# A change to a kernel

A Trainium2 kernel in raw Bass. Each change is traced through the code before it is run; then its result is given, and at the end why.

## The inputs

From the reference program:

~~~python
D_MODEL = 1024
BATCH = 1
SEQ = 512
DEPTH = 2
MIX_WIDTH = D_MODEL
POOL_WIDTH = MIX_WIDTH // 4
POOL_WINDOWS = (2, 4, 8, 16)
POOL_GROUPS = len(POOL_WINDOWS)
POOL_GROUP_DIM = POOL_WIDTH // POOL_GROUPS
HEAD_DIM = 64
ATTN_WIDTH = MIX_WIDTH - POOL_WIDTH
N_HEADS = ATTN_WIDTH // HEAD_DIM
DILATED_PATTERNS = ((128, 1), (512, 4), (2048, 16))
ROPE_THETA = 500000.0
ROPE_DIM = HEAD_DIM // 4
D_FF = 2816
IN_PROJ_WIDTH = POOL_WIDTH + 3 * ATTN_WIDTH
NORM_EPS = 1e-6
MASK_VALUE = -1e30
DEPTH_2 = 1
D_MIX = D_MODEL
D_A = D_MIX // 2
D_B = D_MIX - D_A
H_A = D_A // HEAD_DIM
H_B = D_B // HEAD_DIM
N_KV = 2
GQA = H_B // N_KV
D_KV = N_KV * HEAD_DIM
CHUNK = 128
CMP_BLOCK = 32
CMP_STRIDE = 16
CMP_HIDDEN = 256
SEL_BLOCK = 64
N_SELECT = 16
WINDOW = 512
Q_BLOCK = 128
N_GATES = 3
D_IN = 2 * D_A + D_B + 6 * D_KV + N_GATES * H_B
D_FF_2 = int(math.ceil(8 * D_MODEL / 3 / 256)) * 256
EPS = 1e-6
NEG = -1e30
FORCE = 1e4
_first_inputs = second_inputs
def setup_inputs(seed=0):
    out = dict(first_inputs(seed))
    for name, value in second_inputs(seed + 1).items():
        if name != "x":
            out[name + "_2"] = value
    return out
def setup_inputs(seed=0):
    import zlib
    import numpy as np
    out = dict(_drawn_inputs(seed))
    spreads = {}
    factors = {}
    for name, (base, spread) in spreads.items():
        noise = np.random.default_rng([zlib.crc32(name.encode()), seed]).standard_normal(out[name].shape)
        drawn = base * np.exp(spread * noise) if base else spread * noise
        out[name] = __import__('jax').numpy.asarray(drawn.astype(out[name].dtype))
    for name, factor in factors.items():
        out[name] = (out[name] * factor).astype(out[name].dtype)
    return out
~~~

## The kernel

This version passes the check below. Parts that the changes do not touch are left out, as marked.

~~~python
from contextlib import ExitStack
import numpy as np
import concourse.bass as bass
from concourse import mybir
F32 = mybir.dt.float32
F32R = mybir.dt.float32r
I32 = mybir.dt.int32
ALU = mybir.AluOpType
ACT = mybir.ActivationFunctionType
P = 128
T = 512
D = 1024
# ... lines 13 to 15 left out
FT = DFF // P
NQ = T // P
HD = 64
# ... lines 19 to 24 left out
PAD = 8
POOL_OPS = 2 + 10
# ... lines 27 to 35 left out
U_FFN = 3 * FT
U_PROJ = 2 + 3 * PAIRS
U_OUT = KT
U_LAYER = 2 * U_FFN + U_PROJ + U_OUT
U_PROJ2 = 18
U_BLOCK2 = DEPTH * U_LAYER
U_ALL = U_BLOCK2 + U_PROJ2 + U_OUT + U_FFN
# ... lines 43 to 57 left out
    seen = (16 * np.arange(NCMP)[None, None, :] + 31) <= tq
# ... lines 59 to 73 left out
def build(nc, d):
    ctx = ExitStack()
    with ctx:
# ... lines 77 to 106 left out
        invcount = sb("invcount", [P, 2, T], at=block1)
        poolw = sb("poolw", [P, DEPTH, 2, HD], at=block1)
        mix1 = ExitStack()
        on = sb("on", [P, T], at=mix1)
# ... lines 111 to 124 left out
        padded = sb("padded", [P, 2, PAD + T + PAD], at=mix1)
        win = sb("win", [P, 2, PAD + T + PAD], at=mix1)
        win16 = sb("win16", [P, PAD + T + PAD], at=mix1)
# ... lines 128 to 214 left out
        hi_split = sem("hi_split")
        split_done = sem("split_done")
# ... lines 217 to 236 left out
        pool_step = sem("pool_step")
        pool_evac = sem("pool_evac")
# ... lines 239 to 254 left out
        zeroed = sem("zeroed")
# ... lines 256 to 285 left out
        hid_done = sem("hid_done")
        cmp_mm = sem("cmp_mm")
        cmp_done = sem("cmp_done")
        v2_mm = sem("v2_mm")
        v2_done = sem("v2_done")
        vn_done = sem("vn_done")
        gt_mm = sem("gt_mm")
        gt_done = sem("gt_done")
        ws_done = sem("ws_done")
        sv_mm = sem("sv_mm")
        sv_add = sem("sv_add")
        a_done = sem("a_done")
        norm_mul = sem("norm_mul")
        mh2_done = sem("mh2_done")
        ml2_done = sem("ml2_done")
        stage_open = sem("stage_open")
        staged = sem("staged")
        s2_done = sem("s2_done")
        turn2 = sem("turn2")
        t2_done = sem("t2_done")
        neg2_done = sem("neg2_done")
        exp2_done = sem("exp2_done")
        rec2_done = sem("rec2_done")
        coef2_done = sem("coef2_done")
        p2_done = sem("p2_done")
        cs_done = sem("cs_done")
        ct_step = sem("ct_step")
        ct_done = sem("ct_done")
        ce_done = sem("ce_done")
        cn_step = sem("cn_step")
        cp_done = sem("cp_done")
        ctr_done = sem("ctr_done")
        cpt_done = sem("cpt_done")
        tr2_done = sem("tr2_done")
        pte2_done = sem("pte2_done")
        pv2_done = sem("pv2_done")
        hi2_done = sem("hi2_done")
        lo2_done = sem("lo2_done")
        o2_done = sem("o2_done")
        fin_done = sem("fin_done")
        N_CONST = 6
        N_CONST2 = 14
        STAGED = 4
        LOW_PARTS = 7
        block = ctx.enter_context(nc.Block())
        @block.sync
        def _(sp):
            def load_pair(pair, e, first):
                if not first:
                    sp.wait_ge(split_done, pair * 2 - 2)
                sp.dma_start(raw[:, e, :, :], d["stream"][pair]).then_inc(raw_in[e], 16)
            load_pair(0, 0, True)
            for part in range(4):
                sp.dma_start(x[:, 2 * part:2 * part + 2, :], d["x"][:, 2 * part:2 * part + 2, :]).then_inc(x_in[part], 16)
            load_pair(1, 1, True)
            with sp.Fori(1, U_BLOCK2 // 4 + 1) as i:
                for e in range(2):
                    load_pair(i * 2 + e, e, False)
            sp.wait_ge(x_done, 7 * 8)
            for dst, name in ((wst, "ws_2"), (causal, "c_causal"), (tri, "c_tri"), (cmpbias, "c_cmpbias"),
                              (cmpseen, "c_cmpseen"), (wg, "wg_2"), (gateb, "gate_b_2"), (vec2, "vec_2"),
                              (poscol, "pos_2"), (w2v, "w2v_2")):
                sp.dma_start(dst[tuple([slice(None)] * len(dst.shape))], d[name]).then_inc(const2_in, 16)
            for half in range(2):
                sp.dma_start(w2k[:, :, HD * half:HD * half + HD], d["w2k_2"]).then_inc(const2_in, 16)
                sp.dma_start(bsb[HD * half:HD * half + HD, :, :],
                             d["bs_2"][half:half + 1].to_broadcast([HD, 4, P])).then_inc(const2_in, 16)
            sp.dma_start(w1[:, :, :], d["w1k_2"]).then_inc(w1k_in, 16)
            for e in range(2):
                load_pair((U_BLOCK2 // 4 + 1) * 2 + e, e, False)
            sp.wait_ge(hid_mm, 1)
            sp.dma_start(w1[:, :, :], d["w1v_2"]).then_inc(w1v_in, 16)
            with sp.Fori(U_BLOCK2 // 4 + 2, U_ALL // 4) as i:
                for e in range(2):
                    load_pair(i * 2 + e, e, False)
            for part in range(4):
                sp.wait_ge(fin_done, 2 * part + 2)
                sp.dma_start(d["out"][:, 2 * part:2 * part + 2, :], x[:, 2 * part:2 * part + 2, :])\
                    .then_inc(out_done[part], 16)
            for part in range(4):
# ... lines 366 to 372 stand in the diff
                        if h == 0:
                            pool.wait_ge(raw_in[e], i * 16 + 16)
                        pool.wait_ge(unit_used, u + 1)
                        nc.gpsimd.nop().then_inc(split_begun, 1)
                        src = raw[:, e, h, :].rearrange("p (k n) -> p k n", k=8)
                        nc.gpsimd.tensor_scalar(wh[:, h, :, :], src, 1.0, 1.0, ALU.mult, ALU.mult)\
                            .then_inc(hi_split, 1)
# ... lines 380 to 392 stand in the diff
        @block.tensor
        def _(pe):
            pe.nop().then_inc(unit_used, 2)
            pe.nop().then_inc(tr_done, 3)
            pe.nop().then_inc(pv_done, 2)
            pe.nop().then_inc(tr2_done, 4)
            pe.nop().then_inc(pv2_done, 2)
            pe.nop().then_inc(ctr_done, 1)
            def split_product(bank, slot, k, rh, rl, start, stop):
                mm = nc.tensor.matmul(bank, wh[:, slot, k, :], rh, start=start, stop=False)
                mm = nc.tensor.matmul(bank, wh[:, slot, k, :], rl, start=False, stop=False)
                return nc.tensor.matmul(bank, wl[:, slot, k, :], rh, start=False, stop=stop)
            def sum_of_sums(prep, bank, sums=rstd):
                pe.wait_ge(ones_in, 16)
                pe.wait_ge(sq_used, prep * 8 + 12)
                nc.tensor.matmul(bank[:, :], ones[:, :], sums[:, :], start=True, stop=True).then_inc(ss_done, 1)
            def first_units(prep, u, banks, sums):
                ready = prep if prep < 8 else prep - 1
                def high(e, k):
                    nc.tensor.matmul(banks[e][:, :], wh[:, e, k, :], xh[:, k, :], start=(k == 0), stop=False)
                    nc.tensor.matmul(banks[e][:, :], wl[:, e, k, :], xh[:, k, :], start=False, stop=False)
                def low(e):
                    for k in range(KT):
                        pe.wait_ge(xl_done, ready * 8 + (k + 1))
                        mm = nc.tensor.matmul(banks[e][:, :], wh[:, e, k, :], xl[:, k, :], start=False,
                                              stop=(k == KT - 1))
                    mm.then_inc(unit_used, 1)
                pe.wait_ge(split_done, u + 1)
                for k in range(KT):
                    pe.wait_ge(xh_done, ready * 8 + (k + 1))
                    high(0, k)
                pe.wait_ge(split_done, u + 2)
                for k in range(4):
                    high(1, k)
                low(0)
                sums()
                for k in range(4, KT):
                    high(1, k)
                low(1)
            def unit_blocks(u, slot, bank, ks, hi=xh, lo=xl):
                for k in ks:
                    if k == 0:
                        pe.wait_ge(split_done, u + 1)
                    mm = split_product(bank[:, :], slot, k, hi[:, k, :], lo[:, k, :], k == 0, k == KT - 1)
                if ks[-1] == KT - 1:
                    mm.then_inc(unit_used, 1)
            def feed_forward(n, prep, ready, u0):
                first_units(ready, u0, B[0:2], lambda: sum_of_sums(prep, B[7]))
                unit_blocks(u0 + 2, 0, B[2], range(KT))
                unit_blocks(u0 + 3, 1, B[3], range(KT))
                with pe.Fori(1, FT // 2) as i:
                    for j in range(4):
                        pe.wait_ge(gu_evac, i * 4 + (n * 2 * FT + (j - 3)))
                        unit_blocks(i * 4 + (u0 + j), j % 2, B[j], range(KT))
                for m in range(KT):
                    if m >= 4:
                        pe.wait_ge(x_done, (ready + 1) * 8 + (m - 3))
                    for f in range(FT):
                        unit, k = divmod(m * FT + f, KT)
                        if m == 0:
                            pe.wait_ge(act_done, f + 1 + n * FT)
                        if k == 0:
                            pe.wait_ge(split_done, unit + 1 + (u0 + 2 * FT))
                        mm = split_product(B[down_bank(m)][:, :], unit % 2, k, acth[:, f, :], actl[:, f, :],
                                           f == 0, f == FT - 1)
                        if k == KT - 1:
                            mm.then_inc(unit_used, 1)
                        elif f == FT - 1:
                            mm.then_inc(acc_done, 1)
            def mixer1(l):
                u0 = l * U_LAYER + U_FFN
                first_units(l * 3 + 1, u0, B[0:2], lambda: sum_of_sums(l * 3 + 1, B[7]))
                unit_blocks(u0 + 2, 0, B[6], range(KT))
                for n, bank in ((3, B[3]), (4, B[4])):
                    unit_blocks(u0 + n, n % 2, bank, range(KT))
                def fill(j, work, count):
                    slot = (1 + j) % 2
                    for n, k in [work.pop(0) for _ in range(count)]:
                        if k == 0:
                            pe.wait_ge(proj_read, l * U_PROJ + (2 if j == 0 and n < 2 else j * 3 + (4 + n)))
# ... lines 473 to 496 left out
                def values(h):
# ... lines 498 to 503 left out
                    for kt in range(NQ):
                        for a in range(2):
                            r = slice(HD * a, HD * (a + 1))
# ... lines 507 to 516 left out
                def pooled_map(t):
                    pe.wait_ge(pool_step, (l + 1) * POOL_OPS)
                    pe.wait_ge(proj_read, (l + 1) * U_PROJ)
                    pe.nop().then_inc(pe_turn, 1)
                    for h in (0, HD):
                        mm = nc.tensor.matmul(B[t][h:h + HD, :], poolw[h:h + HD, l, t, :],
                                              padded[h:h + HD, t, PAD:PAD + T], start=True, stop=True)
# ... lines 524 to 562 left out
            for l in range(DEPTH):
                feed_forward(l * 2, l * 3, l * 3, l * U_LAYER)
                mixer1(l)
                feed_forward(l * 2 + 1, l * 3 + 2, l * 3 + 2, l * U_LAYER + (U_FFN + U_PROJ + U_OUT))
# ... lines 567 to 708 left out
            with pe.Fori(0, NKV) as g:
# ... lines 710 to 747 left out
        def _(act):
# ... lines 749 to 769 left out
            def feed_forward(n):
                with act.Fori(0, FT // 2) as i:
# ... lines 772 to 774 left out
            def high_q(pair, e):
                act.wait_ge(rope_done, pair * 2 + 1)
                for a in range(2):
                    r = slice(HD * a, HD * (a + 1))
# ... lines 779 to 846 left out
            for l in range(DEPTH):
                scaled_parts(l * 3, lambda m: gains[:, l, 0, m:m + 1])
                if l == 0:
                    for dst, name in ((ident, "c_ident"), (gains2, "gains2"), (band, "c_band"),
                                      (invcount, "c_invcount"), (poolw, "poolw"), (poolscale, "poolscale")):
                        act.dma_start(dst[tuple([slice(None)] * len(dst.shape))], d[name]).then_inc(const_in, 16)
# ... lines 853 to 938 left out
            with act.Fori(0, NKV) as g:
# ... lines 940 to 948 left out
                for hd in range(4):
                    r = slice(HD * (hd % 2), HD * (hd % 2 + 1))
# ... lines 951 to 982 left out
        def _(dve):
# ... lines 984 to 990 left out
            def angles():
# ... lines 992 to 1003 left out
                V.tensor_scalar(k[:, :], a[:, :], 1.0 / TURN, MAGIC, ALU.mult, ALU.add).then_inc(tables_done, 1)
                dve.wait_ge(tables_done, 1)
                V.tensor_scalar(k[:, :], k[:, :], -MAGIC, None, ALU.add).then_inc(tables_done, 1)
                for n, c in enumerate((C1, C2, C3)):
                    dve.wait_ge(tables_done, 2 + n)
                    V.scalar_tensor_tensor(a[:, :], k[:, :], -c, a[:, :], ALU.mult, ALU.add).then_inc(tables_done, 1)
# ... lines 1010 to 1012 left out
                V.tensor_scalar(k[:, :], a[:, :], TURN / 4, None, ALU.add).then_inc(trig, 1)
# ... lines 1014 to 1016 left out
                V.tensor_tensor(k[:, :], k[:, :], rstd[:, :], ALU.add).then_inc(trig, 1)
# ... lines 1018 to 1020 left out
                V.tensor_scalar(cos[:, :], cos[:, :], ropecol[:, 1:2], ropecol[:, 2:3], ALU.mult, ALU.add)\
# ... lines 1022 to 1028 left out
            def inverse_rms(prep, number, bank):
                dve.wait_ge(ss_done, number + 1)
                V.tensor_scalar(rstd[:, :], bank[:, :], 1.0 / D, EPS, ALU.mult, ALU.add).then_inc(mean_done, 1)
                invert(rstd, prep)
            def add_squares(at, to, first):
# ... lines 1034 to 1036 left out
                else:
                    dve.wait_ge(sq_used, at + 4 - (to is cos))
                    V.tensor_tensor(to[:, :], to[:, :], square_place(at), ALU.add).then_inc(sq_used, 1)
            def low_part(ready, m, g):
                dve.wait_ge(xh_done, ready * 8 + (m + 1))
                V.scalar_tensor_tensor(xl[:, m, :], x[:, m, :], g, xh[:, m, :].bitcast(F32), ALU.mult, ALU.subtract)\
                    .then_inc(xl_done, 1)
            def update(m, factor, bank, sem_, value):
                dve.wait_ge(sem_, value)
                V.scalar_tensor_tensor(x[:, m, :], B[bank][:, :], factor, x[:, m, :], ALU.mult, ALU.add)\
                    .then_inc(x_done, 1)
            def updates(factor, done, after, bank=lambda m: m):
                for m in range(KT + 1):
                    if m < KT:
                        update(m, factor, bank(m), *done(m))
                    if m > 0:
                        after(m - 1)
            def prepared(prep, ready, g):
                def after(m):
                    low_part(ready, m, g(m))
                    add_squares(prep * 8 + m, rstd, m == 0)
                return after
            def feed_forward(n):
                def evacuate(f, e):
                    if not isinstance(f, int):
                        dve.wait_ge(act_done, f + (n * FT - 1))
                    for j, dst in ((0, gn), (1, un)):
                        dve.wait_ge(unit_used, f * 2 + (ffn_unit[0] + (j + 3)))
                        V.tensor_tensor(dst[:, e, :], B[2 * e + j][:, :], rstd[:, :], ALU.mult)\
                            .then_inc(gu_evac, 1)
                def finish(f, e, at):
                    h, lo = acth[:, at, :], actl[:, at, :]
                    if not isinstance(at, int):
                        h, lo = h.rearrange("p a t -> p (a t)"), lo.rearrange("p a t -> p (a t)")
                    dve.wait_ge(gu_evac, f * 2 + (n * 2 * FT + 2))
                    dve.wait_ge(silu_done, f + (n * FT + 1))
                    V.tensor_tensor(h, gn[:, e, :], un[:, e, :], ALU.mult).then_inc(act_part, 1)
                    V.tensor_tensor(un[:, e, :], gn[:, e, :], un[:, e, :], ALU.mult).then_inc(act_part, 1)
                    dve.wait_ge(act_part, f * 2 + (n * 2 * FT + 2))
                    V.tensor_tensor(lo, un[:, e, :], h.bitcast(F32), ALU.subtract).then_inc(act_done, 1)
                evacuate(0, 0)
                evacuate(1, 1)
                finish(0, 0, 0)
                with dve.Fori(1, FT // 2) as i:
                    evacuate(i * 2, 0)
                    finish(i * 2 - 1, 1, bass.ds(i * 2 - 1, 1))
                    evacuate(i * 2 + 1, 1)
                    finish(i * 2, 0, bass.ds(i * 2, 1))
                finish(FT - 1, 1, FT - 1)
            ffn_unit = [0]
            def down_done(n, u0):
                def done(m):
                    unit, k = divmod(m * FT + FT - 1, KT)
                    if k == KT - 1:
                        return unit_used, u0 + (2 * FT + unit + 3)
                    return acc_done, n * 6 + (m + 1 if m < 3 else m)
                return done
            def mixer1(l):
                u0 = l * U_LAYER + U_FFN
                dve.wait_ge(const_in, 16 * N_CONST)
                V.tensor_tensor(cosr[:, :], cos[:, :], rstd[:, :], ALU.mult).then_inc(pool_step, 1)
                V.tensor_tensor(sinr[:, :], sin[:, :], rstd[:, :], ALU.mult).then_inc(pool_step, 1)
                ps = l * POOL_OPS
                dve.wait_ge(pool_step, ps + 2)
                dve.wait_ge(zeroed, l * 3 + 3)
                def rope(pair, which, u, bank, part=None):
                    n = pair * 2 + which
                    if part != 1:
                        dve.wait_ge(unit_used, u + 3)
                        V.tensor_tensor(ropet[:, 1, :], bank[:, :], cosr[:, :], ALU.mult).then_inc(rope_a, 1)
                    for a in {None: range(4), 0: (0, 1), 1: (2, 3)}[part]:
                        b = a ^ 1
                        V.tensor_tensor(ropet[32 * b:32 * b + 32, 0, :], bank[32 * a:32 * a + 32, :],
                                        sinr[32 * a:32 * a + 32, :], ALU.mult).then_inc(rope_a, 1)
                    if part != 0:
                        dve.wait_ge(rope_a, n * ROPE_READS + ROPE_READS)
                        dve.nop().then_inc(proj_read, 1)
                        V.tensor_tensor(qk[:, which, :], ropet[:, 0, :], ropet[:, 1, :], ALU.add)\
                            .then_inc(rope_done, 1)
                        dve.wait_ge(rope_done, n + 1)
                def low_q(pair, e):
                    dve.wait_ge(qk_hi, pair * 6 + 2)
                    for a in range(2):
                        r, o = slice(HD * a, HD * (a + 1)), slice(HD * (1 - a), HD * (2 - a))
                        V.scalar_tensor_tensor(qs[o, e, a, :], qk[r, 0, :], -SCALE, qs[r, e, a, :].bitcast(F32),
                                               ALU.mult, ALU.subtract).then_inc(qk_lo, 1)
                def low_k(pair, e, a):
                    r = slice(HD * a, HD * (a + 1))
                    dve.wait_ge(qk_hi, pair * 6 + (2 * a + 4))
                    V.tensor_tensor(kl[r, e, a, :], qk[r, 1, :], ks[r, e, a, :].bitcast(F32), ALU.subtract)\
                        .then_inc(qk_lo, 1)
                def v_out(pair, u, bank):
                    dve.wait_ge(unit_used, u + 3)
                    V.tensor_tensor(vraw[:, :], bank[:, :], rstd[:, :], ALU.mult).then_inc(v_evac, 1)
                    dve.wait_ge(v_evac, pair + 1)
                    dve.nop().then_inc(proj_read, 1)
                rope(l * PAIRS, 0, u0, B[0])
                rope(l * PAIRS, 1, u0 + 1, B[1])
                low_q(l * PAIRS, 0)
# ... lines 1136 to 1171 stand in the diff
                                           mh1[:, t, :].bitcast(F32), ALU.mult, ALU.subtract).then_inc(ml_done, 1)
                def reciprocals(j):
                    dve.wait_ge(exp_done, l * STEPS + (8 * j + 8))
                    V.reciprocal(srec[:, :], sden[:, j % 2, :]).then_inc(rec_done, 1)
                def normalise(j):
                    dve.wait_ge(num_done, l * PAIRS + (j + 2))
                    dve.wait_ge(ot_done, l * PAIRS + (j + 1))
                    V.tensor_tensor(on[:, :], on[:, :], B[6][:, :], ALU.mult).then_inc(on_done, 1)
                def low_output(j, done):
                    dve.wait_ge(mh_done, l * 8 + done)
                    V.tensor_tensor(ml1[:, 2 + j, :], on[:, :], mh1[:, 2 + j, :].bitcast(F32), ALU.subtract)\
                        .then_inc(ml_done, 1)
                for j in range(PAIRS):
                    e, more = j % 2, j < PAIRS - 1
                    pair, u = l * PAIRS + (j + 1), u0 + (5 + j * 3)
                    slot = (1 + j) % 2
                    for s in range(8):
                        g = 8 * j + s
                        dve.wait_ge(s_done, l * STEPS + (g + 1))
                        dve.wait_ge(tr_done, l * STEPS + (g + 1))
                        dve.nop().then_inc(dve_turn, 1)
                        off = 384 - P * (s // 2)
                        V.tensor_tensor_reduce(sc[:, g % 3, :], B[(5, 2)[g % 2]][:, :], band[:, off:off + T], 1.0,
                                               3.0e38, ALU.add, ALU.min, smin[:, s:s + 1]).then_inc(t_done, 1)
                        if s == 0:
                            v_out(l * PAIRS + j, u0 + (2 + j * 3 if j == 0 else 4 + j * 3), B[6 if j == 0 else j % 2])
                        if j == 0 and s < 2:
                            pool_out(s)
                        if s == 1 and j > 0:
                            reciprocals(j - 1)
                        if s == 4 and j > 0:
                            normalise(j - 1)
                        if s in (2, 3) and more:
                            rope(pair, 0, u, B[slot], s - 2)
                        if s in (4, 5) and more:
                            rope(pair, 1, u + 1, B[1 - slot], s - 4)
                        if s == 6 and more:
                            low_q(pair, 1 - e)
                            low_k(pair, 1 - e, 0)
                        if s == 7 and more:
# ... lines 1212 to 1221 stand in the diff
                pool_low(1)
                normalise(PAIRS - 1)
                low_output(PAIRS - 1, 8)
            for part in range(4):
                dve.wait_ge(x_in[part], 16)
                dve.nop().then_inc(x_done, 2)
            dve.wait_ge(gains_in, 16)
            first = prepared(0, 0, lambda m: gains[:, 0, 0, m:m + 1])
            for m in range(KT):
                first(m)
            for l in range(DEPTH):
                uf, uo = l * U_LAYER, l * U_LAYER + (U_FFN + U_PROJ)
                inverse_rms(l * 3, l * 3, B[7])
                ffn_unit[0] = uf
                feed_forward(l * 2)
                if l == 0:
                    angles()
                updates(0.5, down_done(l * 2, uf), prepared(l * 3 + 1, l * 3 + 1, lambda m: gains[:, l, 1, m:m + 1]),
                        down_bank)
                inverse_rms(l * 3 + 1, l * 3 + 1, B[7])
                mixer1(l)
                updates(1.0, lambda m: (unit_used, uo + (m + 3)),
                        prepared(l * 3 + 2, l * 3 + 2, lambda m: gains[:, l, 2, m:m + 1]))
                inverse_rms(l * 3 + 2, l * 3 + 2, B[7])
                ffn_unit[0] = uo + U_OUT
                feed_forward(l * 2 + 1)
                if l < DEPTH - 1:
                    updates(0.5, down_done(l * 2 + 1, uo + U_OUT),
                            prepared(l * 3 + 3, l * 3 + 3, lambda m: gains[:, l + 1, 0, m:m + 1]), down_bank)
            V.tensor_tensor(gain12[:, :], gains2[:, 0, :], gains2[:, 1, :], ALU.mult).then_inc(gain12_set, 1)
            dve.wait_ge(gain12_set, 1)
            def twice_normed(m):
                low_part(6, m, gain12[:, m:m + 1])
                add_squares(6 * 8 + 2 * m, rstd, m == 0)
                add_squares(6 * 8 + 2 * m + 1, cos, m == 0)
            updates(0.5, down_done(3, uo + U_OUT), twice_normed, down_bank)
            dve.wait_ge(ss_done, 7)
            V.tensor_scalar(rstd2[:, :], B[0][:, :], 1.0 / D, EPS, ALU.mult, ALU.add).then_inc(both_means, 1)
            dve.wait_ge(ss_done, 8)
            V.tensor_scalar(rstd[:, :], B[1][:, :], 1.0 / D, None, ALU.mult).then_inc(both_means, 1)
            dve.wait_ge(both_means, 2)
            V.scalar_tensor_tensor(rstd[:, :], rstd2[:, :], EPS, rstd[:, :], ALU.mult, ALU.add).then_inc(mean_done, 1)
            dve.wait_ge(mean_done, 7)
            dve.nop().then_inc(mean_done, 1)
            invert(rstd, 6)
            def residual():
                invert(rstd2, 7)
                for m in range(KT):
                    V.scalar_tensor_tensor(x[:, m, :], x[:, m, :], gains2[:, 0, m:m + 1], rstd2[:, :], ALU.mult,
                                           ALU.mult).then_inc(x_done, 1)
                dve.wait_ge(x_done, 8 * 8)
            u0 = U_BLOCK2
            dve.wait_ge(const2_in, 16 * N_CONST2)
            V.tensor_copy(wgh[:, :, :], wg[:, :, :]).then_inc(wg_part, 1)
            dve.wait_ge(wg_part, 1)
            V.tensor_tensor(wgl[:, :, :], wg[:, :, :], wgh[:, :, :].bitcast(F32), ALU.subtract).then_inc(wg_done, 1)
            V.tensor_tensor(wst[:, :, :], wst[:, :, :],
                            causal[:, :].rearrange("p (a n) -> p a n", a=1).to_broadcast([P, 8, P]), ALU.mult)\
                .then_inc(ws_done, 1)
            def bank(n):
                dve.wait_ge(unit_used, u0 + n + 3)
                return B[4 + n % 4]
            def scaled(n, dst, last):
                V.tensor_tensor(dst, bank(n)[:, :], rstd[:, :], ALU.mult).then_inc(last, 1)
            def inverse_rms2(n, b, width):
                dve.wait_ge(ss2_done, n + 1)
                V.tensor_scalar(rstd2[:, :], b[:, :], 1.0 / width, EPS, ALU.mult, ALU.add).then_inc(mean2, 1)
                dve.wait_ge(root2, n + 1)
                V.reciprocal(rstd2[:, :], rstd2[:, :]).then_inc(rstd2_done, 1)
                dve.wait_ge(rstd2_done, n + 1)
            def normalised_v():
                inverse_rms2(0, B[3], 512)
                for t in range(4):
                    dve.wait_ge(sq2_done, t + 1)
                    V.scalar_tensor_tensor(gv[:, t, :], gv[:, t, :], vec2[:, 0, t:t + 1], rstd2[:, :],
                                           ALU.mult, ALU.mult).then_inc(vn_done, 1)
            def gate_sums():
                dve.wait_ge(gate_mm, 1)
                V.tensor_tensor(qall[0:NGATE, 0, :], B[0][0:NGATE, :], rstd[0:NGATE, :], ALU.mult).then_inc(gate_a, 1)
            def gate_columns():
# ... lines 1302 to 1313 left out
            def gated(t):
# ... lines 1315 to 1318 left out
                V.tensor_tensor(svt(t), B[2 * (t % 2)][:, :].rearrange("p (c n) -> p c n", c=NQ),
                                bsb[:, t:t + 1, :].to_broadcast([P, NQ, P]), ALU.add).then_inc(sv_add, 1)
                dve.wait_ge(sv_add, t + 1)
                V.tensor_tensor(gu[:, t, :], gu[:, t, :], shifted[:, t % 2, :], ALU.mult).then_inc(a_done, 1)
            def normed(n, src, base):
# ... lines 1324 to 1326 left out
                for t in range(4):
                    dve.wait_ge(norm_mul, 4 * (n - 1) + t + 1)
                    dve.wait_ge(mh2_done, 4 * (n - 1) + t + 1)
                    V.tensor_tensor(ml2[:, base + t, :], src[:, t, :], mh2[:, base + t, :].bitcast(F32), ALU.subtract)\
                        .then_inc(ml2_done, 1)
            beside = {
# ... lines 1333 to 1337 left out
            for n in range(U_PROJ2):
# ... lines 1339 to 1341 left out
                elif n < 2:
# ... lines 1343 to 1346 left out
                    for kv in range(NKV):
                        r = slice(HD * kv, HD * kv + HD)
# ... lines 1349 to 1352 left out
                    for kv in range(NKV):
                        v = shifted[:, kv, :].rearrange("p (n s two) -> p s n two", s=8, two=2)
                        for half in range(2):
                            V.tensor_tensor(blk[:, which, 8 * half:8 * half + 8, NCMP * kv:NCMP * (kv + 1)],
                                            v[:, :, half:half + NCMP, 0],
                                            poscol[:, which, 8 * half:8 * half + 8]
                                            .rearrange("p (s a) -> p s a", a=1).to_broadcast([P, 8, NCMP]), ALU.add)\
# ... lines 1360 to 1381 left out
                for work in beside.get(n, ()):
# ... lines 1383 to 1388 left out
            def compressed_max(g, hh):
# ... lines 1390 to 1392 left out
                V.tensor_tensor(scc[:, :, :], B[5][:, 0:NQ * (NCMP + 1)].rearrange("p (i n) -> p i n", i=NQ)[:, :, 0:NCMP],
                                cmpbias[:, :, :], ALU.add).then_inc(ct_step, 1)
# ... lines 1395 to 1397 left out
                V.tensor_tensor(scc[:, :, :], scc[:, :, :], wide(cmax[:, :]), ALU.subtract).then_inc(ct_done, 1)
# ... lines 1399 to 1410 left out
            with dve.Fori(0, NKV) as g:
                dve.wait_ge(hi2_done, g * LOW_PARTS + 1)
                V.tensor_tensor(kcl[:, :], kcall[:, bass.ds(g, 1), :].rearrange("p a t -> p (a t)"),
                                kch[:, :].bitcast(F32), ALU.subtract).then_inc(lo2_done, 1)
                for n in range(2):
                    dve.wait_ge(hi2_done, g * LOW_PARTS + (n + 2))
                    V.tensor_tensor(kl2[:, n, :], kdup[:, n, bass.ds(g, 1), :].rearrange("p a t -> p (a t)"),
                                    kh2[:, n, :].bitcast(F32), ALU.subtract).then_inc(lo2_done, 1)
                def low_queries(hd):
                    a = hd % 2
                    r, o = slice(HD * a, HD * (a + 1)), slice(HD * (1 - a), HD * (2 - a))
                    dve.wait_ge(hi2_done, g * LOW_PARTS + (hd + 4))
                    V.tensor_tensor(qs2[o, hd, :], qall[r, bass.ds(g * 2 + hd // 2, 1), :].rearrange("p a t -> p (a t)"),
                                    qs2[r, hd, :].bitcast(F32), ALU.subtract).then_inc(lo2_done, 1)
# ... lines 1425 to 1450 left out
                for s in range(16):
# ... lines 1452 to 1458 left out
                    for c in range(2):
                        V.tensor_tensor_reduce(sc2[:, s % 4, c, 0:n], B[1 + 2 * c + par][:, 0:n], tri[:, off:off + n],
                                               1.0, -3.0e38, ALU.add, ALU.max, smax2[:, par, c:c + 1])\
# ... lines 1462 to 1555 left out
~~~

## The check

Each version is built for the chip and then run in the instruction-level simulator with its race detector on. The run must end, and the outputs must be finite and agree with the reference within bounds. A version can fail by a data race, a semaphore race, a deadlock, NaN or inf, wrong values, a read of memory that it has not written, or a refusal by the build. The simulator fills memory that was never written with NaN and refuses most reads of bytes that still belong to an earlier tile.

## Change 1, to the kernel above

~~~diff
--- before.py
+++ after.py
@@ -366,7 +366,36 @@
                 sp.wait_ge(out_done[part], 16)
         @block.gpsimd
         def _(pool):
-            def split_units(i):
+            E = PAD + T + PAD
+            low, high = slice(0, HD), slice(HD, P)
+            inner = slice(PAD, PAD + T)
+            add, mul, sub = ALU.add, ALU.mult, ALU.subtract
+            pool_ops = [
+                (win[:, :, 1:E], padded[:, :, 0:E - 1], padded[:, :, 1:E], add),
+                (win16[:, PAD - 6:PAD + T + 6], win[:, 1, PAD - 7:PAD + T + 5],
+                 win[:, 1, PAD - 5:PAD + T + 7], add),
+                (win[high, 1, inner], win[high, 0, PAD - 1:PAD + T - 1],
+                 win[high, 0, PAD + 1:PAD + T + 1], add),
+                (win[high, 0, inner], win[high, 1, inner], invcount[high, 0, :], mul),
+                (win[low, 0, inner], win[low, 0, inner], invcount[low, 0, :], mul),
+                (win[:, 1, PAD - 4:PAD + T + 4], win16[:, PAD - 6:PAD + T + 2],
+                 win16[:, PAD - 2:PAD + T + 6], add),
+                (win16[high, inner], win[high, 1, PAD - 4:PAD + T - 4],
+                 win[high, 1, PAD + 4:PAD + T + 4], add),
+                (win[low, 1, inner], win[low, 1, inner], invcount[low, 1, :], mul),
+                (win[high, 1, inner], win16[high, inner], invcount[high, 1, :], mul),
+                (padded[:, :, inner], win[:, :, inner], padded[:, :, inner], sub),
+            ]
+            def pool_op(l, n, u):
+                o, in0, in1, op = pool_ops[n]
+                if n == 0:
+                    pool.wait_ge(pool_evac, l * 2 + 2)
+                    pool.wait_ge(zeroed, l * 3 + 3)
+                pool.wait_ge(split_done, u + 1)
+                pool.wait_ge(pool_step, l * POOL_OPS + (n + 2))
+                nc.gpsimd.tensor_tensor(o, in0, in1, op).then_inc(pool_step, 1)
+                pool.wait_ge(pool_step, l * POOL_OPS + (n + 3))
+            def split_units(i, beside=lambda n, u: None):
                 for e in range(2):
                     for h in range(2):
                         u = i * 4 + (2 * e + h)
@@ -380,13 +409,19 @@
                         pool.wait_ge(hi_split, u + 1)
                         nc.gpsimd.tensor_tensor(wl[:, h, :, :], src, wh[:, h, :, :].bitcast(F32),
                                                 ALU.subtract).then_inc(split_done, 1)
+                        beside(2 * e + h, u)
             with pool.Fori(0, DEPTH) as l:
                 with pool.Fori(0, U_FFN // 4 + 1) as i:
                     split_units(l * (U_LAYER // 4) + i)
                 nc.gpsimd.memset(kl[:, :, :, :].bitcast(F32), 0.0).then_inc(zeroed, 1)
                 nc.gpsimd.memset(padded[:, :, :], 0.0).then_inc(zeroed, 1)
                 nc.gpsimd.memset(win[:, :, :], 0.0).then_inc(zeroed, 1)
-                with pool.Fori(U_FFN // 4 + 1, U_LAYER // 4) as i:
+                split_units(l * (U_LAYER // 4) + (U_FFN // 4 + 1))
+                split_units(l * (U_LAYER // 4) + (U_FFN // 4 + 2), lambda n, u: pool_op(l, n - 1, u) if n else None)
+                for group in range(2):
+                    split_units(l * (U_LAYER // 4) + (U_FFN // 4 + 3 + group), lambda n, u: pool_op(l, 4 * group + n + 3, u)
+                                if 4 * group + n + 3 < len(pool_ops) else None)
+                with pool.Fori(U_FFN // 4 + 5, U_LAYER // 4) as i:
                     split_units(l * (U_LAYER // 4) + i)
             with pool.Fori(U_BLOCK2 // 4, U_ALL // 4) as i:
                 split_units(i)
@@ -1136,36 +1171,12 @@
                 low_k(l * PAIRS, 0, 0)
                 low_k(l * PAIRS, 0, 1)
                 dve.nop().then_inc(dve_turn, 1)
-                E = PAD + T + PAD
-                low, high = slice(0, HD), slice(HD, P)
-                inner = slice(PAD, PAD + T)
-                add, mul, sub = ALU.add, ALU.mult, ALU.subtract
-                pool_ops = [
-                    (2, win[:, :, 1:E], padded[:, :, 0:E - 1], padded[:, :, 1:E], add),
-                    (3, win16[:, PAD - 6:PAD + T + 6], win[:, 1, PAD - 7:PAD + T + 5],
-                     win[:, 1, PAD - 5:PAD + T + 7], add),
-                    (4, win[high, 1, inner], win[high, 0, PAD - 1:PAD + T - 1],
-                     win[high, 0, PAD + 1:PAD + T + 1], add),
-                    (5, win[high, 0, inner], win[high, 1, inner], invcount[high, 0, :], mul),
-                    (5, win[low, 0, inner], win[low, 0, inner], invcount[low, 0, :], mul),
-                    (7, win[:, 1, PAD - 4:PAD + T + 4], win16[:, PAD - 6:PAD + T + 2],
-                     win16[:, PAD - 2:PAD + T + 6], add),
-                    (8, win16[high, inner], win[high, 1, PAD - 4:PAD + T - 4],
-                     win[high, 1, PAD + 4:PAD + T + 4], add),
-                    (8, win[low, 1, inner], win[low, 1, inner], invcount[low, 1, :], mul),
-                    (10, win[high, 1, inner], win16[high, inner], invcount[high, 1, :], mul),
-                    (11, padded[:, :, inner], win[:, :, inner], padded[:, :, inner], sub),
-                ]
                 def pool_out(t):
                     dve.wait_ge(unit_used, u0 + (t + 6))
                     V.tensor_tensor(padded[:, t, PAD:PAD + T], B[3 + t][:, :], rstd[:, :], ALU.mult)\
                         .then_inc(pool_evac, 1)
                     dve.wait_ge(pool_evac, l * 2 + (t + 1))
                     dve.nop().then_inc(proj_read, 1)
-                def pool_op(n):
-                    after, o, in0, in1, op = pool_ops[n]
-                    dve.wait_ge(pool_step, ps + after)
-                    V.tensor_tensor(o, in0, in1, op).then_inc(pool_step, 1)
                 def pool_low(t):
                     dve.wait_ge(mh_done, l * 8 + (t + 6))
                     V.scalar_tensor_tensor(ml1[:, t, :], B[t][:, :], poolscale[:, l, t:t + 1],
@@ -1212,10 +1223,6 @@
                             low_k(pair, 1 - e, 1)
                         if s == 7 and j > 0:
                             low_output(j - 1, j)
-                        if s in (0, 1, 7) and 1 <= j <= 4:
-                            n = (j - 1) * 3 + (0, 1, 7).index(s)
-                            if n < len(pool_ops):
-                                pool_op(n)
                         if s == 7 and not more:
                             pool_low(0)
                 reciprocals(PAIRS - 1)
~~~

### Trace

1. The diff, hunk by hunk.
 - Pool hunk 1: adds `pool_ops` (ten entries on `win`, `win16`, `padded`, `invcount`) and `pool_op(l, n, u)`, which waits on `pool_evac`, `zeroed`, `split_done` and `pool_step` and increments `pool_step`. `split_units` gains a `beside` argument.
 - Pool hunk 2: `beside(2 * e + h, u)` after each unit's `wl` subtract. Four groups are taken out of the loop and written one by one; the loop now starts at `U_FFN // 4 + 5`.
 - DVE hunk 1: removes `pool_ops`, the names `E, low, high, inner, add, mul, sub`, and DVE's `pool_op`.
 - DVE hunk 2: removes the calls at `s in (0, 1, 7)`, `1 <= j <= 4`.

2. Constants. D_FF 2816 gives FT = 22, so U_FFN = 66. ATTN_WIDTH 768 gives 12 heads, and the mixer uses PAIRS = 6, so U_PROJ = 20, U_OUT = 8 and U_LAYER = 132 + 28 = 160. Then U_LAYER // 4 = 40 and U_FFN // 4 = 16. Both the `u0 + (2 + j * 3 ...)` indices and `8 * KT`-style counts agree with that.

3. Are all units still split exactly once? The first loop covers groups 0 to 16, units 0 to 67. The explicit groups are 17, 18, 19 and 20, units 68 to 83. The loop then runs 21 to 39, units 84 to 159. Layer 1 adds 40 groups throughout. Nothing is skipped or doubled, so `raw_in[e]`, `hi_split` and `split_done` keep their counts. The index `l * 40 + 17` is the same kind of affine register expression as the passing `l * (U_LAYER // 4) + i`.

4. Which operations does each group issue? Group 18: n = 0 gives None; n = 1, 2, 3 give ops 0, 1, 2 after units 73, 74, 75. Group 19 (`group` = 0): ops 3 to 6 after units 76 to 79. Group 20: ops 7, 8, 9 after units 80 to 82, while n = 3 gives index 10, not below 10, so nothing. The lambda reads `group` while its own iteration is running, so late binding does no harm. Ten operations, each once, in the old order.

5. Counts on `pool_step`. Layer 0: DVE's `cosr` and `sinr` raise it to 2. Op 0 waits 2, raises to 3, waits 3; op 9 waits 11 and raises to 12. `pooled_map` waits `(l + 1) * POOL_OPS` = 12. Layer 1: DVE raises to 14, op 0 waits 14, op 9 ends at 24, and PE waits 24. The totals match.

6. Two engines now increment one semaphore; can a wait be met by the wrong increments? DVE's `dve.wait_ge(pool_step, ps + 2)` needs `cosr` and `sinr`. No Pool increment of that layer can precede value `ps + 2`, since op 0 waits for it, and also for `pool_evac` from a later DVE instruction. For layer 1, the increments to 13 and 14 must follow layer 0's op 9: `pooled_map` waits 12 on PE, and DVE reaches layer 1 only after `updates(1.0, lambda m: (unit_used, uo + (m + 3)), ...)`, behind later PE work. The output product also consumes the pooled result through `pool_low`. The sets of increments are ordered.

7. Does Pool blocking at op 0 starve PE, and so DVE, for ever? In layer 0, u0 = 66. Op 0 sits after unit 73 = u0 + 7 and waits `pool_evac` ≥ 2, which DVE gives at j = 0, s = 1 by `pool_out(1)`. That needs `unit_used` u0 + 7, meaning unit u0 + 4 = 70 used, plus scores 0 and 1 of pair 0. Units through 73 are split already, covering pair 1's q, k and v (u0 + 5 to u0 + 7), which is all that `fill` can take at j = 0. The next unit, 74 = u0 + 8, belongs to pair 2 and j = 1.

8. Reaching unit 73 itself: its split waits `unit_used` 74, and with the initial 2 that means units 0 to 71 used. Unit 71 is pair 1's q, whose fill waits `proj_read` 2, given by the two ropes before the step loop. Nothing there depends on op 0. Some of the `fill` placement is left out, but no split that j = 0 could need is behind the block. The last op, after unit 82 = u0 + 16, waits only on Pool's own split and chain; that split needs unit 80 = u0 + 14, pair 4's q, before the pooled map. `pooled_map` needs `proj_read` 20, hence units to u0 + 19, which Pool splits after op 9 with no wait on the map. No cycle.

9. Data order on Pool. The Trainium skill's GPSIMD page warns that consecutive Pool instructions are no barrier between its cores. Each new op ends with `pool.wait_ge(pool_step, ... (n + 3))`, so the next starts after completion. The first also waits `zeroed` 3l + 3, covering the memsets of `win` and `padded`. The following split touches `wh`, `wl`, `raw`, not these buffers.

10. Sources from other engines. `padded[:, t, ...]` is written by DVE under `pool_evac`; op 0 waits both. `invcount` arrives under `const_in`; DVE waits `16 * N_CONST` before `cosr`, whose `pool_step` increment Pool awaits, so that load is ordered through DVE.

11. Written bytes. `win` columns 0 to 527 are zeroed, then op 0 writes 1 to 527 from `padded`. Op 1 writes `win16` 2 to 525 from `win` 1 to 524 and 3 to 526. Op 5 reads `win16` 2 to 521 and 6 to 525, and writes `win[:, 1]` 4 to 523; op 6 reads 4 to 515 and 12 to 523. All were written first. Ops 4 and 7 are in place on identical patterns, and op 9 overwrites its own second input element by element.

12. Legality on GpSimd: all operands are SBUF; `add`, `mul` and `sub` on fp32 tensors are ordinary elementwise operations. Each op's operands share start partition 0 or 64. PSUM stays with DVE in `pool_out`, which the Trainium skill's PSUM page requires, since GpSimd cannot reach it.

13. Did the DVE removal drop an ordering someone relied on? The next writer of `padded` is layer 1's memset on Pool, after op 9 on Pool itself, and PE's read of `padded` precedes the output units that layer 1's splits follow. `win` and `win16` may share bytes with feed-forward buffers; those are written after DVE and PE have passed `pooled_map`, which waited for op 9. Conversely op 1's write of `win16` follows `pool_evac`, thus the feed-forward's end. The allocation lines are left out, but this chain holds for any earlier feed-forward owner.

14. Names: `ps` is still defined and used in DVE. The printed mixer code uses none of `E`, `low`, `high`, `inner`; `pooled_map` writes its slices out. No space is added.

15. Weighing: no fault was found. The riskiest new access is op 0's read of `padded` on Pool, ordered by `pool.wait_ge(pool_evac, l * 2 + 2)`; the possible deadlock closes because units to u0 + 7 are split before that wait. The values use the same operations in the same order. The forecast is a pass.

Verdict before the run: it passes the check (chance of passing: 88 in 100).

### Result

The version passed the check. It also gave the right result on a Trainium2 chip.

## Why change 1 passed

A near version failed with a data race:

~~~text
RaceCondition: Serialization hazard (Pool instruction with Q7 core 4 reading SBUF partitions 64-79 then Pool instruction with Q7 core 0 reading SBUF partitions 64-79): the earlier instruction is Pool instruction #178 and engine Pool is only synchronized with Pool instructions through #177 when the current instruction issues; two Q7 cores both reading, or both writing, the same 16 SBUF partitions at the same time can corrupt data and hang the Pool engine (seen on trn2 hardware). Make the Pool engine wait for the earlier instruction's completion before it issues the current one.
Earlier instruction:
[cut]
~~~

From that version to this one:

~~~diff
--- before.py
+++ after.py
@@ -372,27 +372,29 @@
             add, mul, sub = ALU.add, ALU.mult, ALU.subtract
             pool_ops = [
-                (2, win[:, :, 1:E], padded[:, :, 0:E - 1], padded[:, :, 1:E], add),
-                (3, win16[:, PAD - 6:PAD + T + 6], win[:, 1, PAD - 7:PAD + T + 5],
+                (win[:, :, 1:E], padded[:, :, 0:E - 1], padded[:, :, 1:E], add),
+                (win16[:, PAD - 6:PAD + T + 6], win[:, 1, PAD - 7:PAD + T + 5],
                  win[:, 1, PAD - 5:PAD + T + 7], add),
-                (4, win[high, 1, inner], win[high, 0, PAD - 1:PAD + T - 1],
+                (win[high, 1, inner], win[high, 0, PAD - 1:PAD + T - 1],
                  win[high, 0, PAD + 1:PAD + T + 1], add),
-                (5, win[high, 0, inner], win[high, 1, inner], invcount[high, 0, :], mul),
-                (5, win[low, 0, inner], win[low, 0, inner], invcount[low, 0, :], mul),
-                (7, win[:, 1, PAD - 4:PAD + T + 4], win16[:, PAD - 6:PAD + T + 2],
+                (win[high, 0, inner], win[high, 1, inner], invcount[high, 0, :], mul),
+                (win[low, 0, inner], win[low, 0, inner], invcount[low, 0, :], mul),
+                (win[:, 1, PAD - 4:PAD + T + 4], win16[:, PAD - 6:PAD + T + 2],
                  win16[:, PAD - 2:PAD + T + 6], add),
-                (8, win16[high, inner], win[high, 1, PAD - 4:PAD + T - 4],
+                (win16[high, inner], win[high, 1, PAD - 4:PAD + T - 4],
                  win[high, 1, PAD + 4:PAD + T + 4], add),
-                (8, win[low, 1, inner], win[low, 1, inner], invcount[low, 1, :], mul),
-                (10, win[high, 1, inner], win16[high, inner], invcount[high, 1, :], mul),
-                (11, padded[:, :, inner], win[:, :, inner], padded[:, :, inner], sub),
+                (win[low, 1, inner], win[low, 1, inner], invcount[low, 1, :], mul),
+                (win[high, 1, inner], win16[high, inner], invcount[high, 1, :], mul),
+                (padded[:, :, inner], win[:, :, inner], padded[:, :, inner], sub),
             ]
-            def pool_op(l, n):
-                after, o, in0, in1, op = pool_ops[n]
+            def pool_op(l, n, u):
+                o, in0, in1, op = pool_ops[n]
                 if n == 0:
                     pool.wait_ge(pool_evac, l * 2 + 2)
                     pool.wait_ge(zeroed, l * 3 + 3)
-                pool.wait_ge(pool_step, l * POOL_OPS + after)
+                pool.wait_ge(split_done, u + 1)
+                pool.wait_ge(pool_step, l * POOL_OPS + (n + 2))
                 nc.gpsimd.tensor_tensor(o, in0, in1, op).then_inc(pool_step, 1)
-            def split_units(i, beside=lambda n: None):
+                pool.wait_ge(pool_step, l * POOL_OPS + (n + 3))
+            def split_units(i, beside=lambda n, u: None):
                 for e in range(2):
                     for h in range(2):
@@ -408,5 +410,5 @@
                         nc.gpsimd.tensor_tensor(wl[:, h, :, :], src, wh[:, h, :, :].bitcast(F32),
                                                 ALU.subtract).then_inc(split_done, 1)
-                        beside(2 * e + h)
+                        beside(2 * e + h, u)
             with pool.Fori(0, DEPTH) as l:
                 with pool.Fori(0, U_FFN // 4 + 1) as i:
@@ -416,7 +418,7 @@
                 nc.gpsimd.memset(win[:, :, :], 0.0).then_inc(zeroed, 1)
                 split_units(l * (U_LAYER // 4) + (U_FFN // 4 + 1))
-                split_units(l * (U_LAYER // 4) + (U_FFN // 4 + 2), lambda n: pool_op(l, n - 1) if n else None)
+                split_units(l * (U_LAYER // 4) + (U_FFN // 4 + 2), lambda n, u: pool_op(l, n - 1, u) if n else None)
                 for group in range(2):
-                    split_units(l * (U_LAYER // 4) + (U_FFN // 4 + 3 + group), lambda n: pool_op(l, 4 * group + n + 3)
+                    split_units(l * (U_LAYER // 4) + (U_FFN // 4 + 3 + group), lambda n, u: pool_op(l, 4 * group + n + 3, u)
                                 if 4 * group + n + 3 < len(pool_ops) else None)
                 with pool.Fori(U_FFN // 4 + 5, U_LAYER // 4) as i:
~~~

The change could most easily have broken where a start-64 operation follows a full-width one on Pool. By the settled rule, Q7 cores count from an operand's start partition. The `wl` subtract starts at 0, so core 4 reads partitions 64-79. Op 2, with `win[high, 0, ...]`, starts at 64, so core 0 reads those same partitions. Separate buffers do not help: the message says two cores reading the same 16 partitions can corrupt data and hang Pool.

After op 0, which also waited on `pool_evac` and `zeroed`, the near version's `pool_op` waited only on `pool_step`. For op 2 that value, 4, proves op 1 finished, but the unit split in between had ended with an unawaited `wl` subtract. The likely pair is that subtract as #178 and op 2 after it. The `hi_split` wait covers the `tensor_scalar` before it, likely #177, which fits "only synchronized ... through #177". The message does not name the pair.

Here `pool.wait_ge(split_done, u + 1)` holds each operation until its own unit's subtract completes; `u` is passed through `beside` for that. On the other side, `pool.wait_ge(pool_step, l * POOL_OPS + (n + 3))` finishes the operation before the next split's start-0 `tensor_scalar`. That half has no run of its own.

The trace in hindsight. The forecast was right. Steps 3 to 5 recount correctly: groups 17 to 20, ten operations, `pool_step` 12 and 24. Steps 7 and 8, with units 73 and 82, close the deadlock, and the pass agrees.
Step 9 came nearest the real risk but was incomplete. It quoted the trailing wait, treated the core warning as one of data order, and dismissed the split because it touches other buffers. It never tied `split_done` to the two-core hazard, nor did step 12, which noted start partitions 0 and 64. Step 15 named op 0, which starts at 0, as riskiest.
Steps 2, 7, 8 and 13 rested partly on left-out lines: the values of FT and PAIRS, the fill placement and the allocations.

To carry over. When operations starting at partition 64 are interleaved with full-width ones on Pool, check that completion waits stand both before and after each, even where the buffers differ, because the cores are counted from each operand's start partition.
